# A change to a kernel

A Trainium2 kernel in Tile. Each change is traced through the code before it is run; then its result is given, and at the end why.

## The inputs

From the reference program:

~~~python
D_MODEL = 1024
BATCH = 1
SEQ = 512
DEPTH = 1
DEC_BATCH = 8
DEC_SEQ = 16
PAST_LEN = 1024
CHUNK = 64
N_MEM = 256
EPS = 1e-6
A_HEADS = 8
A_HEAD_DIM = 64
A_WIDTH = A_HEADS * A_HEAD_DIM
A_PAST_CHUNKS = 8
A_WINDOW = A_PAST_CHUNKS * CHUNK
A_BAND = A_WINDOW + CHUNK
A_MAX_REL = 128
A_N_REL = 2 * A_MAX_REL + 1
B_HEADS = 4
B_HEAD_DIM = 128
B_WIDTH = B_HEADS * B_HEAD_DIM
B_CONV = 4
C_HEADS = 16
C_HEAD_DIM = 64
C_INNER = C_HEADS * C_HEAD_DIM
C_GROUPS = 2
C_STATE = 128
C_XBC = C_INNER + 2 * C_GROUPS * C_STATE
C_CONV = 4
X_HEADS = 4
X_HEAD_DIM = D_MODEL // X_HEADS
D_FF = 2816
F_CONV = 3
IN_SPLITS = (3 * A_WIDTH, 3 * B_WIDTH, B_HEADS, B_HEADS, B_WIDTH, C_INNER, C_XBC, C_HEADS, 3 * D_MODEL)
N_IN = 3 * A_WIDTH + 3 * B_WIDTH + 2 * B_HEADS + B_WIDTH + C_INNER + C_XBC + C_HEADS + 3 * D_MODEL
kernel_name = 'hybrid_chunk_stream_encoder_step'
~~~

The reference program's inputs, by name, type and shape:

~~~text
x_prompt: float32 [1, 512, 1024]
x_sample: float32 [8, 16, 1024]
cache_attn_k: float32 [1, 8, 512, 8, 64]
cache_attn_v: float32 [1, 8, 512, 8, 64]
state_b_conv: float32 [1, 8, 3, 1536]
state_b_rec: float32 [1, 8, 4, 128, 128]
state_c_conv: float32 [1, 8, 3, 1536]
state_c_ssm: float32 [1, 8, 16, 64, 128]
state_ffn_conv: float32 [1, 8, 2, 2816]
cache_mem_k: float32 [1, 8, 256, 4, 256]
cache_mem_v: float32 [1, 8, 256, 4, 256]
mem_prompt: float32 [1, 256, 1024]
norm_mix: float32 [1, 1024]
w_in: float32 [1, 1024, 9240]
a_rel_bias: float32 [1, 257, 8]
b_conv_w: float32 [1, 4, 1536]
b_a_log: float32 [1, 4]
b_dt_bias: float32 [1, 4]
b_norm: float32 [1, 128]
c_conv_w: float32 [1, 4, 1536]
c_conv_b: float32 [1, 1536]
c_dt_bias: float32 [1, 16]
c_a_log: float32 [1, 16]
c_d: float32 [1, 16]
c_norm: float32 [1, 1024]
w_br_a: float32 [1, 512, 1024]
w_br_b: float32 [1, 512, 1024]
w_br_c: float32 [1, 1024, 1024]
w_out: float32 [1, 1024, 1024]
norm_x: float32 [1, 1024]
norm_mem: float32 [1, 1024]
wx_q: float32 [1, 1024, 1024]
wx_k: float32 [1, 1024, 1024]
wx_v: float32 [1, 1024, 1024]
wx_o: float32 [1, 1024, 1024]
norm_ffn: float32 [1, 1024]
w_up: float32 [1, 1024, 5632]
f_conv_w: float32 [1, 3, 2816]
f_conv_b: float32 [1, 2816]
w_down: float32 [1, 2816, 1024]
norm_final: float32 [1024]
~~~

## The kernel

This version passes the check below. Parts that the changes do not touch are left out, as marked.

~~~python
from contextlib import ExitStack
import concourse.bass as bass
import concourse.tile as tile
from concourse import mybir
from concourse.masks import make_identity
F32 = mybir.dt.float32
F32R = mybir.dt.float32r
I32 = mybir.dt.int32
AF = mybir.ActivationFunctionType
ALU = mybir.AluOpType
AX = mybir.AxisListType
PSUM = bass.MemoryType.PSUM
DRAM = bass.MemoryType.DRAM
P = 128
D = 1024
NK = 8
NT = 5
TOK = 640
HALF = 320
FF = 2816
NFF = 22
EPS = 1e-6
NEG = -3.0e38
FA, FS, FB, FC, FP, FX = 0.4, 0.8, 0.9, 1.5, 1.4, 0.75
NGA = 4
LS, LC, LX = 2, 2, 3
SKA = 2
MAGIC = float(0x5F3759DF)
NU = 38
NQ = 18
NW = 6
NS = 32
class Enc:
    def __init__(self, ctx, tc, I, O):
        self.tc, self.nc, self.I, self.O = tc, tc.nc, I, O
        e = ctx.enter_context
        self.cst = e(tc.tile_pool(name="cst", bufs=1))
        self.xp4 = e(tc.tile_pool(name="xp4", bufs=4))
        self.up = e(tc.tile_pool(name="up", bufs=NU))
        self.wp = e(tc.tile_pool(name="wp", bufs=NW))
        self.qp = e(tc.tile_pool(name="qp", bufs=NQ))
        self.xpp = e(tc.tile_pool(name="xpp", bufs=2))
        self.sm = e(tc.tile_pool(name="sm", bufs=NS))
        self.ps = e(tc.tile_pool(name="ps", bufs=2, space=PSUM))
        self.dr = e(tc.tile_pool(name="dr", bufs=1, space=DRAM))
        self.n = 0
        self.units, self.posts, self.done, self.credit = [], [], set(), 0.0
    def nm(self, s):
        self.n += 1
        return f"{s}{self.n}"
    def U(self, s, dt=F32, shape=(P, TOK)):
        return self.up.tile(list(shape), dt, name=self.nm(s), tag="U")
    def Q(self, s):
        return self.qp.tile([P, P], F32, name=self.nm(s), tag="Q")
    def SM(self, s, shape, dt=F32):
        return self.sm.tile(list(shape), dt, name=self.nm(s), tag="sm")
    def C(self, s, shape, dt=F32):
        return self.cst.tile(list(shape), dt, name=s, tag=s)
    def PD(self, s):
        return self.ps.tile([P, 2, 512], F32, name=self.nm(s), tag="D", bufs=2)
    def PP(self, s):
        return self.ps.tile([P, 512], F32, name=self.nm(s), tag="P", bufs=4)
    def add(self, name, gen, after=()):
        self.units.append((name, gen, set(after)))
    def tick(self):
        self.posts = [g for g in self.posts if next(g, self) is not self]
    def step(self):
        if not self.units or not self.units[0][2] <= self.done:
            return None
        name, gen, _ = self.units[0]
        for us in gen:
            return us
        while self.posts:
            self.tick()
        self.done.add(name)
        self.units.pop(0)
        return 0.0
    def pump(self, us):
        self.credit += us
        while self.credit > 0:
            c = self.step()
            if c is None:
                self.credit = 0.0
                break
            self.credit -= c
    def need(self, *names):
        for name in names:
            while name not in self.done:
                assert self.step() is not None, name
    def drive(self, gen, k=1.0):
        for us in gen:
            self.pump(us * k)
    def weave(self, *gens, lead=0):
        gens = list(gens)
        for _ in range(lead):
# ... lines 96 to 106 left out
    def fmj(self, wk, X, post, m=P, c=0, nm="fm", split=False):
        ps = self.PD(nm)
        wk = wk() if callable(wk) else wk
        n = len(wk)
        X = X() if callable(X) else X
# ... lines 112 to 122 left out
        if g is not None and next(g, self) is not self:
            self.posts.append(g)
    def tmj(self, wk, X, cb, tiles=range(NT), nm="tm", t0=0):
        wk = wk()
        n = len(wk)
        tiles = list(tiles)
        for i in range(0, len(tiles), 2):
            ps = self.PD(nm)
            pair = tiles[i:i + 2]
            for j, t in enumerate(pair):
                for k in range(n):
                    wh, wl = wk[k]
                    xh, xl = X[k]
                    s = slice((t - t0) * P, (t - t0 + 1) * P)
                    for p, (a, b) in enumerate(((xh, wh), (xl, wh), (xh, wl))):
                        self.mm(ps[:, j, :256], a[:, s], b,
                                start=(k == 0 and p == 0), stop=(k == n - 1 and p == 2))
                    if k % 2:
                        yield 0.64
            self.tick()
            cb(pair, ps)
    def load2(self, out, in_):
        self.nc.sync.dma_start(out, in_)
    def mm(self, out, lhsT, rhs, start=True, stop=True):
        self.nc.tensor.matmul(out, lhsT=lhsT, rhs=rhs, start=start, stop=stop)
    def tr(self, out, in_):
        b = in_.base_partition() if callable(in_.base_partition) else in_.base_partition
        k = in_.shape[0]
        self.nc.tensor.transpose(out, in_, self.ident[b:b + k, b:b + k])
    def tt(self, out, a, b, op, eng=None):
        (eng or self.nc.vector).tensor_tensor(out, a, b, op=op)
    def stt(self, out, a, s, b, op0, op1):
        self.nc.vector.scalar_tensor_tensor(out, a, s, b, op0=op0, op1=op1)
    def act(self, out, in_, f=AF.Copy, **kw):
        self.nc.scalar.activation(out, in_, f, **kw)
    def load(self, out, in_):
        self.nc.sync.dma_start(out, in_)
    def store(self, out, in_):
        self.nc.sync.dma_start(out, in_)
    def split(self, h, l, x, eng=None):
        self.act(h, x)
        self.tt(l, x, h.bitcast(F32), ALU.subtract, eng)
    def rsqrt(self, v_in, scale, eps, post=1.0):
        nc, n = self.nc, v_in.shape[1]
# ... lines 167 to 173 left out
        for _ in range(3):
# ... lines 175 to 180 left out
            return r
        return y
    def sumsq(self, x, acc):
        n = x.shape[1]
        junk = self.Q("junk") if n <= P else self.U("junk", shape=(P, n))
        self.act(junk[:, :n], x, AF.Square, accum_out=acc)
    def weights(self, w, c0, width, k0, nk):
        per = 1024 // P // (width // P) if width >= P else 8
        out = []
        for a in range(0, nk, per):
            n = min(per, nk - a)
            raw = self.wp.tile([P, per, width], F32, name=self.nm("raw"), tag="raw", bufs=2,
                               padded_shape=None)
            src = w[(k0 + a) * P:(k0 + a + n) * P, c0:c0 + width]
            self.load(raw[:, :n, :], src.rearrange("(k p) c -> p k c", p=P))
            out += self.split_w(raw, n, width)
        return out
    def split_w(self, raw, n, width):
        out = []
        half = max(1, raw.shape[1] // 2)
        for b in range(0, n, half):
            m = min(half, n - b)
            h = self.wp.tile([P, half, width], F32R, name=self.nm("wh"), tag="wh")
            l = self.wp.tile([P, half, width], F32R, name=self.nm("wl"), tag="wl")
            x = raw[:, b:b + m, :]
            self.act(h[:, :m, :], x)
            self.last_l = self.nc.gpsimd.tensor_tensor(l[:, :m, :], x, h[:, :m, :].bitcast(F32), op=ALU.subtract)
            out += [(h[:, i, :], l[:, i, :]) for i in range(m)]
        return out
    def setup(self):
        nc, I = self.nc, self.I
        def ones(name):
            t = self.C(name, [P, P])
            nc.gpsimd.memset(t, 1.0)
            return t
        def keep(t, pattern, base, cm, op=ALU.is_ge):
            v = t
            if len(pattern) == 2:
                v = t.rearrange("p (a b) -> p a b", b=pattern[1][1])
            nc.gpsimd.affine_select(out=v, in_=v, pattern=pattern, compare_op=op, fill=0.0,
                                    base=base, channel_multiplier=cm)
        self.one = ones("one")
        self.mi = ones("mi")
        keep(self.mi, [[1, P]], 0, -1)
        self.ms = ones("ms")
        keep(self.ms, [[-1, P]], -1, 1)
        def block(t, b):
            keep(t, [[-b, P // b], [0, b]], 0, 1)
            keep(t, [[b, P // b], [0, b]], b - 1, -1)
        self.blk = ones("blk")
        block(self.blk, 16)
        self.mi_s = self.C("mi_s", [P, P])
        self.ms_s = self.C("ms_s", [P, P])
        self.tt(self.mi_s, self.mi, self.blk, ALU.mult, nc.gpsimd)
        self.tt(self.ms_s, self.ms, self.blk, ALU.mult, nc.gpsimd)
        self.msr, self.ms_sr = self.C("msr", [P, P], F32R), self.C("ms_sr", [P, P], F32R)
        self.act(self.msr, self.ms)
        self.act(self.ms_sr, self.ms_s)
        self.lvl = []
        prev = self.ident
        for s in (1, 2, 4, 8, 16, 32, 64):
            cur = self.one
            if s < 64:
                cur = self.Q("cb")
                nc.gpsimd.memset(cur, 1.0)
                block(cur, 2 * s)
            m = self.C(f"lvl{s}", [P, P])
            self.tt(m, cur, prev, ALU.subtract, nc.gpsimd)
            self.tt(m, m, self.mi, ALU.mult, nc.gpsimd)
            self.lvl.append(m)
            prev = cur
        nc.gpsimd.tensor_scalar(self.lvl[0], self.lvl[0], -1.0, 1.0, op0=ALU.mult, op1=ALU.mult)
        self.blkc = self.C("blkc", [P, 8])
        nc.gpsimd.memset(self.blkc, 1.0)
        keep(self.blkc, [[-16, 8]], 0, 1)
        keep(self.blkc, [[16, 8]], 15, -1)
        self.par = self.C("par", [P, 2])
        v = self.blkc.rearrange("p (a c) -> p c a", c=2)
        nc.vector.tensor_reduce(self.par, v, axis=AX.X, op=ALU.add)
        va = self.Q("va")
        r = 0
        self.vcol = {}
        for name, ap in (("bcw", I["b_conv_w"][0].rearrange("i (f p) -> (i f) p", p=P)),
                         ("ccw", I["c_conv_w"][0].rearrange("i (f p) -> (i f) p", p=P)),
                         ("ccb", I["c_conv_b"].rearrange("o (f p) -> (o f) p", p=P)),
                         ("cn", I["c_norm"].rearrange("o (f p) -> (o f) p", p=P)),
                         ("bn", I["b_norm"])):
            n = ap.shape[0]
            self.load(va[r:r + n, :], ap)
            self.vcol[name] = (0, r)
            r += n
        vb = self.Q("vb")
        q = 0
        for name, ap in (("fcw", I["f_conv_w"][0].rearrange("i (f p) -> (i f) p", p=P)),
                         ("fcb", I["f_conv_b"].rearrange("o (f p) -> (o f) p", p=P))):
            n = ap.shape[0]
            self.load(vb[q:q + n, :], ap)
            self.vcol[name] = (1, q)
            q += n
        self.vec = []
        for j, (t, n) in enumerate(((va, r), (vb, q))):
            ps = self.PP("vps")
            self.tr(ps[:, :n], t[:n, :])
# ... lines 284 to 288 left out
        for name, n in (("b_dt_bias", 4), ("c_dt_bias", 16), ("b_a_log", 4), ("c_a_log", 16), ("c_d", 16)):
            self.load(self.hp[:, c:c + n], I[name][0].partition_broadcast(P))
            c += n
        self.nega = self.C("nega", [P, 20])
        self.act(self.nega, self.hp[:, 20:40], AF.Exp)
        nc.vector.tensor_single_scalar(self.nega, self.nega, -1.0, op=ALU.mult)
    def vc(self, name, i):
        j, r = self.vcol[name]
        return self.vec[j][:, r + i:r + i + 1]
    def conv_states(self):
        I = self.I
        self.cstate = {}
        for key, name, nf, h in (("b", "state_b_conv", 12, 3), ("c", "state_c_conv", 12, 3),
                                 ("f", "state_ffn_conv", NFF, 2)):
            rows = 8 * h
            dst = self.C(f"st_{key}", [P, nf, rows])
            src = I[name][0].rearrange("b i c -> (b i) c")
            for f0 in range(0, nf, 4):
                n = min(4, nf - f0)
                t = self.U("cs", shape=(P, 512))
                self.load(t[:rows, :n * P], src[:, f0 * P:(f0 + n) * P])
                ps = self.PP("csp")
                for j in range(n):
                    self.tr(ps[:, j * rows:(j + 1) * rows], t[:rows, j * P:(j + 1) * P])
                self.act(dst[:, f0:f0 + n, :], ps[:, :n * rows].rearrange("p (a b) -> p a b", b=rows))
            self.cstate[key] = dst
    def rel_table(self):
        nc = self.nc
        self.relt = self.dr.tile([P, 8, 384], F32, name="relt")
        for i in range(8):
            t = self.U("rel", shape=(P, 384))
            self.load(t[:, 127:384], self.I["a_rel_rev"][i].partition_broadcast(P))
            nc.gpsimd.tensor_copy(t[:, 0:127], t[:, 127:128].broadcast_to([P, 127]))
            self.store(self.relt[:, i, :], t)
    def rel_ap(self, h, nq, c0, n):
        return bass.AP(tensor=self.relt.tensor, offset=self.relt.offset + h * 384 + 127 + c0,
                       ap=[[8 * 384 - 1, nq], [1, n]])
    def grow(self, g):
        out = []
        for j in range(2):
            t = self.U("grow", shape=(P, 512))
            self.load(t, g[j * 512:(j + 1) * 512].partition_broadcast(P))
            out.append(t)
        return out
    def XT(self, nm):
        t = [[self.xp4.tile([P, 4, TOK], F32R, name=self.nm(nm + a), tag="X", bufs=4) for _ in range(2)] for a in "hl"]
        return t, [(t[0][k // 4][:, k % 4, :], t[1][k // 4][:, k % 4, :]) for k in range(NK)]
    def token_norm(self, x, nm):
        nc = self.nc
# ... lines 338 to 350 left out
        for _ in range(3):
# ... lines 352 to 354 left out
    def norm_tile(self, x, g, nm):
        r = self.token_norm(x, nm)
        for j in range(2):
            xn = self.U("xn", shape=(P, 512))
            self.stt(xn, x[j][:, :512], r[:, 0:1], g[j], ALU.mult, ALU.mult)
            ps = self.PP("nps")
            for i in range(4):
                self.tr(ps[:, i * P:(i + 1) * P], xn[:, i * P:(i + 1) * P])
            yield j, ps.rearrange("p (a b) -> p a b", b=P)
    def norm_T(self, x, gain, nm, tiles=range(NT), to=None):
        g = gain
        (H, L), X = to or self.XT(nm)
        for t in tiles:
            s = slice(t * P, (t + 1) * P)
            for j, ps in self.norm_tile(x[t], g, nm):
                self.act(H[j][:, :, s], ps)
                self.tt(L[j][:, :, s], ps, H[j][:, :, s].bitcast(F32), ALU.subtract)
        return X
    def load_x(self, t):
        src = self.I["x_prompt"][0, t * P:(t + 1) * P] if t < 4 else \
            self.I["x_sample"].rearrange("b s d -> (b s) d")
        out = []
        for j in range(2):
            x = self.U("x", shape=(P, 512))
            self.load(x, src[:, j * 512:(j + 1) * 512])
            out.append(x)
        return out
    def conv(self, ps, key, f, hist, taps, bias, lt):
        nc = self.nc
        step = hist + 16
        base = hist + 512
        xp = self.xpp.tile([P, 688], F32, name=self.nm("xp"), tag="xp")
        nc.gpsimd.memset(xp[:, :hist], 0.0)
        smp = xp[:, base:base + 8 * step].rearrange("p (b c) -> p b c", c=step)
        nc.vector.tensor_copy(smp[:, :, :hist], self.cstate[key][:, f, :].rearrange("p (b c) -> p b c", c=hist))
        self.act(xp[:, hist:hist + HALF], ps[:, 0, :HALF])
        self.act(xp[:, hist + HALF:base], ps[:, 1, :192])
        self.act(smp[:, :, hist:], ps[:, 1, 192:HALF].rearrange("p (b c) -> p b c", c=16))
        t, i, nb = lt
        nc.gpsimd.tensor_copy(t[:, i * hist:(i + 1) * hist], xp[:, 512:512 + hist])
        nc.gpsimd.tensor_copy(
            t[:, (nb + 8 * i) * hist:(nb + 8 * i + 8) * hist].rearrange("p (b c) -> p b c", c=hist),
            xp[:, 512 + step:512 + 9 * step].rearrange("p (b c) -> p b c", c=step)[:, :, :hist])
        n = base + 8 * step - hist
        acc = self.xpp.tile([P, 688], F32, name=self.nm("xc"), tag="xc")
# ... lines 400 to 406 left out
    def silu_conv(self, ps, key, f, hist, taps, bias, lt, nm):
        ap, as_ = self.conv(ps, key, f, hist, taps, bias, lt)
        o = self.U(nm)
        os = o[:, 512:].rearrange("p (b c) -> p b c", c=16)
        self.act(o[:, :512], ap, AF.Tanh)
        self.act(os, as_, AF.Tanh)
        self.stt(o[:, :512], o[:, :512], 1.0, ap, ALU.add, ALU.mult)
        self.stt(os, os, 1.0, as_, ALU.add, ALU.mult)
        return o
    def store_conv(self, lt, cols, hist, op, os):
        t, _, nb = lt
        pt = self.PP("cst")
        self.tr(pt[:9 * hist * nb, :P], t[:, :9 * hist * nb])
        o = self.Q("cso")
        self.act(o[:9 * hist * nb, :], pt[:9 * hist * nb, :P])
        s = os[0].rearrange("b i c -> (b i) c")
        for i, c in enumerate(cols):
            self.store(op[0, 0, :, c:c + P], o[i * hist:(i + 1) * hist, :])
            self.store(s[:, c:c + P], o[(nb + 8 * i) * hist:(nb + 8 * i + 8) * hist, :])
    def decays(self, X):
        nc = self.nc
        w = self.I["w_in"][0]
        raw = self.wp.tile([P, 8, 24], F32, name="rawd", tag="raw", bufs=2)
        wv = w.rearrange("(k p) c -> p k c", p=P)
        self.load(raw[:, :, 0:8], wv[:, :, 3072:3080])
        self.load(raw[:, :, 8:24], wv[:, :, 6152:6168])
        h = self.wp.tile([P, 8, 24], F32R, name="rawdh", tag="wh")
        l = self.wp.tile([P, 8, 24], F32R, name="rawdl", tag="wl")
        self.split(h, l, raw, nc.vector)
        yield from self.fmj([(h[:, k, :], l[:, k, :]) for k in range(NK)], X, self.decays_post, m=24, nm="dps")
    def decays_post(self, ps):
# ... lines 438 to 495 left out
        self.dt = self.sp[:, :, 4:20]
    def tr5(self, src, cols=None):
        p1, p2 = self.PP("t5a"), self.PP("t5b")
        for t in range(4):
            self.tr(p1[:, t * P:(t + 1) * P], src(t))
        self.tr(p2[:, :P], src(4))
        return p1, p2
    def gdn_dense(self, h, X):
        nc = self.nc
        w = self.I["w_in"][0]
        bc3 = lambda ap, n: ap.unsqueeze(2).broadcast_to([P, n, P])
        r5 = lambda t: t.rearrange("p (a b) -> p a b", b=P)
        res = self.RB[h] = {}
        lt = self.Q("lt")
        def post(kind):
            f = kind * 4 + h
            def run(ps):
                c = self.silu_conv(ps, "b", f, 3, [self.vc("bcw", i * 12 + f) for i in range(4)], None,
                                   (lt, kind, 3), "bc")
                if kind < 2:
                    res["qk"[kind]] = c
                    if kind == 1:
                        res["kqs"] = self.U("kqs", shape=(P, 8, 2, 16))
                        res["ss"] = self.SM("bss", [P, 2 * NT])
                    nc.gpsimd.tensor_copy(res["kqs"][:, :, 1 - kind, :],
                                          c[:, 512:].rearrange("p (a b) -> p a b", b=16))
                yield
                ss = res["ss"]
                p1, p2 = self.tr5(lambda t: c[:, t * P:(t + 1) * P])
                if kind == 1:
                    o = res["kd"] = self.U("btm")
                    self.act(o[:, :512], p1)
                    self.act(o[:, 512:], p2[:, :P])
                if kind < 2:
                    for t in range(NT):
                        self.sumsq(p1[:, t * P:(t + 1) * P] if t < 4 else p2[:, :P],
                                   ss[:, kind * NT + t:kind * NT + t + 1])
                if kind == 0:
                    r = self.rsqrt(ss, 1.0, EPS)
                    sc = res["sc"] = self.SM("bsc", [P, 5, NT])
                    rq, rk = r[:, :NT], r[:, NT:]
                    self.stt(sc[:, 0, :], ss[:, NT:], EPS, rk, ALU.add, ALU.mult)
                    self.tt(sc[:, 1, :], rk, rk, ALU.mult)
                    self.tt(sc[:, 2, :], sc[:, 1, :], self.kdsc[:, :, h], ALU.mult)
                    self.tt(sc[:, 1, :], sc[:, 1, :], self.beta[:, :, h], ALU.mult)
                    nc.vector.tensor_single_scalar(sc[:, 3, :], rq, P ** -0.5, op=ALU.mult)
                    self.stt(sc[:, 4, :], rq, 1.0 / P ** 2, rq, ALU.mult, ALU.mult)
                if kind < 2:
                    return
                self.store_conv((lt, 0, 3), [j * 512 + h * P for j in range(3)], 3,
                                self.O["b_conv_prompt"], self.O["b_conv_sample"])
                sc = res["sc"]
                self.tt(r5(res["kd"]), r5(res["kd"]), bc3(sc[:, 2, :], NT), ALU.mult, nc.gpsimd)
                o = res["v"] = self.U("btm")
                self.tt(r5(o[:, :512]), r5(p1), bc3(sc[:, 0, 0:4], 4), ALU.mult)
                nc.vector.tensor_scalar(o[:, 512:], p2[:, :P], sc[:, 0, 4:5], None, op0=ALU.mult)
            return run
        def gate(ps):
            gs = self.U("gs")
            gv = gs.rearrange("p (a b) -> p a b", a=2)
            self.act(gv, ps[:, :, :HALF], AF.Tanh, scale=0.5)
            self.stt(gv, gv, 1.0, ps[:, :, :HALF], ALU.add, ALU.mult)
            res["gs"] = gs
        for kind in (1, 0, 2):
            f = kind * 4 + h
            yield from self.fmj(lambda: self.weights(w, 1536 + f * P, P, 0, NK), X, post(kind), nm="bps")
        yield from self.fmj(lambda: self.weights(w, 3080 + h * P, P, 0, NK), X, gate, nm="gps")
    def gdn_solve(self, h):
        nc = self.nc
        R = self.RB[h]
# ... lines 566 to 589 left out
        self.tt(ai[:, 512:], db[:, 512:], self.mi_s, ALU.mult, gp)
        def pair(lf, rf):
            p1, p2 = self.PP("pa"), self.PP("pb")
            for t in range(4):
                self.mm(t5(p1, t), lf(t), rf(t))
            self.mm(p2[:, :P], lf(4), rf(4))
            return p1, p2
# ... lines 597 to 606 left out
        L = self.U("L")
# ... lines 608 to 610 left out
        E = um
        self.tt(r5(E), r5(um), b5(self.lvl[0]), ALU.mult, gp)
        self.tt(r5(E), r5(E), b5(self.ident), ALU.add, gp)
        F = self.U("F")
        Y = self.U("Y")
# ... lines 616 to 642 left out
    def gdn_run(self, h):
        nc, I, O = self.nc, self.I, self.O
        gp = nc.vector
        r5 = lambda t: t.rearrange("p (a b) -> p a b", b=P)
        R = self.RB[h]
# ... lines 648 to 753 left out
    def ssd_pre(self, g, t):
        R = self.RC[g]
# ... lines 756 to 762 left out
        mi, ms = (self.mi_s, self.ms_sr) if smp else (self.mi, self.msr)
        gp = self.nc.gpsimd
        GME = (self.nc.vector, self.nc.gpsimd)
        S = R[t] = {}
# ... lines 767 to 795 left out
    def ssd_run(self, g, t):
        nc, O = self.nc, self.O
        gp = nc.vector
        R = self.RC[g]
# ... lines 800 to 806 left out
        py = self.PP("py")
# ... lines 808 to 841 left out
        nc, I, O = self.nc, self.I, self.O
# ... lines 843 to 856 left out
        src = I["state_c_ssm"][0, :, h0:h0 + 8].rearrange("b (i a) p n -> (a p) b i n", a=2)
# ... lines 858 to 895 left out
    def z_gate(self, g, X):
        w = self.I["w_in"][0]
        ys = self.ys[g]
        for q in range(2):
            def cb(pair, ps):
                n = len(pair)
                zt = self.U("zt", shape=(P, 2, 256))
                self.act(zt[:, :n, :], ps[:, :n, :256], AF.Tanh, scale=0.5)
                self.stt(zt[:, :n, :], zt[:, :n, :], 1.0, ps[:, :n, :256], ALU.add, ALU.mult)
                for j, t in enumerate(pair):
                    yv = ys[t][:, q * 256:(q + 1) * 256]
                    self.tt(yv, yv, zt[:, j, :], ALU.mult)
            yield from self.tmj(lambda: self.weights(w, 3592 + (2 * g + q) * 256, 256, 0, NK), X, cb)
    def c_norm(self, ys):
# ... lines 910 to 917 left out
        Y = []
# ... lines 919 to 935 left out
    def gates(self, X, gcol, tgs, mts):
        w = self.I["w_in"][0]
        for mt in mts:
            def run(ps):
                tg = tgs[mt] = self.U("tg")
                self.act(tg.rearrange("p (a b) -> p a b", a=2), ps[:, :, :HALF], AF.Tanh, scale=0.5)
            yield from self.fmj(lambda: self.weights(w, gcol + mt * P, P, 0, NK), X, run, nm="gps")
    def branch(self, X, Y, wbr, gcol, tgs, first):
        ahead = max(len(tgs), 1)
        yield from self.gates(X, gcol, tgs, range(len(tgs), ahead))
        Y = Y()
        nk = len(Y)
        for mt in range(NK):
            yield from self.gates(X, gcol, tgs, range(mt + ahead, min(mt + ahead + 1, NK)))
            def run(ps):
                tg = tgs.pop(mt)
                tv = tg.rearrange("p (a b) -> p a b", a=2)
                self.stt(tv, tv, 1.0, ps[:, :, :HALF], ALU.add, ALU.mult)
                if first:
                    self.m.append(tg)
                else:
                    self.tt(self.m[mt], self.m[mt], tg, ALU.add)
            if nk == 8:
                wk, c = (lambda: self.weights(wbr, mt * P, P, 0, 8)), 0
            else:
                if mt % 2 == 0:
                    pair = self.weights(wbr, mt * P, 256, 0, nk)
                wk, c = pair, (mt % 2) * P
            yield from self.fmj(wk, Y, run, c=c, nm="pps")
    def halves(self, ys):
        out = []
        for y in ys:
            h, l = self.U("yh", F32R), self.U("yl", F32R)
            self.split(h, l, y)
            out.append((h, l))
        return out
    def attn_v(self, X):
        w = self.I["w_in"][0]
        O = self.O
        V = self.V = [self.U("V", shape=(P, 512)) for _ in range(NT)]
        for c in range(2):
            def cb(pair, ps):
                for j, t in enumerate(pair):
                    self.act(V[t][:, c * 256:(c + 1) * 256], ps[:, j, :256])
            yield from self.tmj(lambda: self.weights(w, 1024 + c * 256, 256, 0, NK), X, cb)
        for t in range(4):
            self.store(O["attn_v_prompt"][0, 0].rearrange("s h d -> s (h d)")[t * P:(t + 1) * P], V[t])
        self.store(O["attn_v_sample"][0].rearrange("b s h d -> (b s) (h d)"), V[4])
    def attn_dense(self, p, X):
        nc, O = self.nc, self.O
        w = self.I["w_in"][0]
        qk = self.QK[p] = []
        if p == 0:
            self.qbd = [self.U("qbd", shape=(P, 2, 8, 32)) for _ in range(2)]
            for i in range(2):
                nc.gpsimd.memset(self.qbd[i], 0.0)
            self.ksm = self.U("ksm", shape=(P, 4, P))
        def post(j):
            def run(ps):
                t = self.U("aqk")
                self.act(t.rearrange("p (a b) -> p a b", a=2), ps[:, :, :HALF], scale=(0.125 if j == 0 else 1.0))
                qk.append(t)
                if j == 0:
                    for h in range(2):
                        nc.vector.tensor_copy(self.qbd[p // 2][64 * h:64 * h + 64, p % 2, :, 16 * h:16 * h + 16],
                                              t[64 * h:64 * h + 64, 512:].rearrange("p (a b) -> p a b", b=16))
                    return
                nc.vector.tensor_copy(self.ksm[:, p, :], t[:, 512:])
                yield
                p1, p2 = self.tr5(lambda i: t[:, i * P:(i + 1) * P])
                kt = self.U("ktm")
                self.act(kt[:, :512], p1)
                self.act(kt[:, 512:], p2[:, :P])
                dst = O["attn_k_prompt"][0, 0].rearrange("s h d -> s (h d)")[:, p * P:(p + 1) * P]
                self.store(dst.rearrange("(t p) c -> p t c", p=P), kt[:, :512].rearrange("p (t c) -> p t c", c=P))
                self.store(O["attn_k_sample"][0].rearrange("b s h d -> (b s) (h d)")[:, p * P:(p + 1) * P], kt[:, 512:])
            return run
        for j in range(2):
            yield from self.fmj(lambda: self.weights(w, j * 512 + p * P, P, 0, NK), X, post(j), nm="aps")
    def softmax(self, e, n, negm, mask=None):
        nc = self.nc
        ss = self.SM("esum", [P, 1])
        self.act(e, e, AF.Exp, bias=negm, accum_out=ss)
        rs = self.SM("ers", [P, 1])
        nc.vector.reciprocal(rs, ss)
        nc.vector.tensor_scalar(e, e, rs, None, op0=ALU.mult)
    def prompt_bias(self, p):
        nc = self.nc
        out = []
        for h in range(2):
            b = self.U("bias", shape=(P, 512))
            self.load(b[:, 256:], self.rel_ap(2 * p + h, P, 0, 256))
            nc.gpsimd.tensor_copy(b[:, 0:256], b[:, 256:257].broadcast_to([P, 256]))
            nc.vector.memset(b[0:64, 448:512], NEG)
            out.append(b)
        return out
    def attn_prompt(self):
        nc = self.nc
        V = self.V
# ... lines 1035 to 1083 left out
    def attn_sample(self):
        nc, I = self.nc, self.I
# ... lines 1086 to 1172 left out
        for b in range(8):
            yield from self.weave(*([scores(b + 1)] if b < 7 else []), out(b), lead=LS if b < 7 else 0)
    def add_proj(self, w, X, x, k0=0, nk=NK, nm="ap", tiles=range(NT), t0=0):
        for c in range(4):
            def cb(pair, ps):
                for j, t in enumerate(pair):
                    xv = x[t][c // 2][:, (c % 2) * 256:(c % 2) * 256 + 256]
                    self.tt(xv, xv, ps[:, j, :256], ALU.add)
            yield from self.tmj(lambda: self.weights(w, c * 256, 256, k0, nk), X, cb, tiles=tiles, nm=nm, t0=t0)
    def mem_norm(self):
        g = self.grow(self.I["norm_mem"][0])
        T = [[self.U("mT" + a, F32R, (P, 2, 256)) for _ in range(4)] for a in "hl"]
        for t in range(2):
            x = []
            for j in range(2):
                x.append(self.U("mx", shape=(P, 512)))
                self.load(x[j], self.I["mem_prompt"][0, t * P:(t + 1) * P, j * 512:(j + 1) * 512])
            s = slice(t * P, (t + 1) * P)
            for j, ps in self.norm_tile(x, g, "mem"):
                for i in range(2):
                    self.act(T[0][2 * j + i][:, :, s], ps[:, 2 * i:2 * i + 2, :])
                for i in range(2):
                    self.tt(T[1][2 * j + i][:, :, s], ps[:, 2 * i:2 * i + 2, :],
                            T[0][2 * j + i][:, :, s].bitcast(F32), ALU.subtract)
        self.MX = [(T[0][k // 2][:, k % 2, :], T[1][k // 2][:, k % 2, :]) for k in range(NK)]
    def mem_kv(self):
        I, O = self.I, self.O
        res = []
        for name, w in (("mem_k_prompt", I["wx_k"][0]), ("mem_v_prompt", I["wx_v"][0])):
            T = [[self.U("mkv", shape=(P, 512)) for _ in range(2)] for _ in range(2)]
            res.append(T)
            dst = O[name][0, 0].rearrange("s h d -> s (h d)")
            for c in range(4):
                def cb(pair, ps):
                    for j, t in enumerate(pair):
                        self.act(T[t][c // 2][:, (c % 2) * 256:(c % 2) * 256 + 256], ps[:, j, :256])
                        if c % 2:
                            self.store(dst[t * P:(t + 1) * P, (c // 2) * 512:(c // 2 + 1) * 512], T[t][c // 2])
                yield from self.tmj(lambda: self.weights(w, c * 256, 256, 0, NK), self.MX, cb, tiles=range(2))
            if w is I["wx_v"]:
                break
            if len(res) == 1:
                K = T
                self.KT = []
        for h in range(4):
            pt = self.PP("mkt")
            for dd in range(2):
                f = 2 * h + dd
                for kt in range(2):
                    self.tr(pt[:, dd * 256 + kt * P:dd * 256 + (kt + 1) * P],
                            K[kt][f // 4][:, (f % 4) * P:(f % 4 + 1) * P])
            o = self.U("mKT", shape=(P, 512))
            self.act(o, pt)
            self.KT.append(o)
        self.MV = res[1]
# ... lines 1228 to 1272 left out
    def cross_sample(self, b, q, OX, S):
        nc, I = self.nc, self.I
# ... lines 1275 to 1279 left out
        R = {}
        def fetch(b):
            K = S["K", b] = []
            for kt in range(2):
                k = [self.U("xck", shape=(P, 512)) for _ in range(2)]
                for i in range(2):
                    self.load2(k[i], ck[b, kt][:, i * 512:(i + 1) * 512])
                K.append(k)
        def scores():
            if b == 0:
                fetch(0)
            K = S["K", b]
# ... lines 1292 to 1358 left out
    def ffn(self, x, X):
        I, O = self.I, self.O
        wu, wd = I["w_up"][0], I["w_down"][0]
        lt = None
        for f0, n in ((0, 8), (8, 8), (16, 6)):
            H = []
            for f in range(f0, f0 + n):
                nb = 4 if f < 20 else 2
                if f % 4 == 0:
                    lt = self.Q("lt")
                s = []
                def gate(ps, f=f, lt=lt, nb=nb, s=s):
                    s.append(self.silu_conv(ps, "f", f, 2, [self.vc("fcw", i * NFF + f) for i in range(3)],
                                            self.vc("fcb", f), (lt, f % 4, nb), "fs"))
                    yield
                    if f % 4 == nb - 1:
                        self.store_conv((lt, 0, nb), [(f - f % 4 + i) * P for i in range(nb)], 2,
                                        O["ffn_conv_prompt"], O["ffn_conv_sample"])
                def up(ps, s=s):
                    t = s[0]
                    sv = t.rearrange("p (a b) -> p a b", a=2)
                    self.tt(sv, sv, ps[:, :, :HALF], ALU.mult)
                    h, l = self.U("hh", F32R), self.U("hl", F32R)
                    self.split(h, l, t)
                    H.append((h, l))
                first = f == 0
                yield from self.fmj(lambda: self.weights(wu, FF + f * P, P, 0, NK), X, gate, nm="fps", split=first)
                yield from self.fmj(lambda: self.weights(wu, f * P, P, 0, NK), X, up, nm="ups", split=first)
            yield from self.add_proj(wd, H, x, k0=f0, nk=n, nm="dn")
    def final(self, x):
        O = self.O
        g = self.grow(self.I["norm_final"])
        for t in range(NT):
            r = self.token_norm(x[t], "fin")
            dst = O["y_prompt"][0, t * P:(t + 1) * P] if t < 4 else O["y_sample"].rearrange("b s d -> (b s) d")
            for j in range(2):
                self.stt(x[t][j], x[t][j], r[:, 0:1], g[j], ALU.mult, ALU.mult)
                self.store(dst[:, j * 512:(j + 1) * 512], x[t][j])
    def run(self):
        I = self.I
        all_ = lambda gen: [None for _ in gen]
        x0 = [self.load_x(0)]
        g = self.grow(I["norm_mix"][0])
        x0 += [self.load_x(t) for t in range(1, NT)]
        self.ident = self.C("ident", [P, P])
        make_identity(self.nc, self.ident)
        X = self.norm_T(x0, g, "xT")
        self.m, self.YA, self.V = [], [], None
        self.QK, self.RB, self.RC, self.YB = {}, {}, {}, {}
        self.ys = [[None] * NT for _ in range(2)]
        w3 = 6168
        self.add("V", self.attn_v(X))
        self.add("A0", self.attn_dense(0, X))
        self.need("V")
        with self.tc.issue_after(self.last_l.ins):
            self.setup()
        self.rel_table()
        self.add("dec", self.decays(X))
        for p in range(1, 4):
            self.add(f"A{p}", self.attn_dense(p, X))
        self.need("A0", "dec")
        self.conv_states()
        self.add("G0", self.gdn_dense(0, X))
        self.add("G1", self.gdn_dense(1, X))
        ta, tb, tc = {}, {}, {}
        self.add("GA", self.gates(X, w3, ta, range(NGA)))
        self.add("BA", self.branch(X, lambda: self.halves(self.YA), I["w_br_a"][0], w3, ta, True), after=("A",))
        self.add("G2", self.gdn_dense(2, X))
        self.add("G3", self.gdn_dense(3, X))
        self.add("S0", self.ssd_dense(0, X))
        self.add("BB", self.branch(X, lambda: self.halves([self.YB[h] for h in range(4)]), I["w_br_b"][0],
                                   w3 + 1024, tb, False), after=("B",))
        self.add("S1", self.ssd_dense(1, X))
        self.add("Z0", self.z_gate(0, X), after=("C0",))
# ... lines 1433 to 1444 left out
        self.drive(self.ssd_pre(*seq[0]))
        for i, (g, t) in enumerate(seq):
            nxt = seq[i + 1:i + 2]
            if nxt and nxt[0][0] == 1:
# ... lines 1449 to 1455 left out
        self.add("GC", self.gates(X, w3 + 2048, tc, range(2)))
        self.add("BC", self.branch(X, lambda: self.c_norm(self.ys), I["w_br_c"][0], w3 + 2048, tc, False))
        self.need("BC")
        M = []
        for mt in range(NK):
            h, l = self.U("mh", F32R), self.U("ml", F32R)
            self.act(h, self.m[mt], scale=0.5)
            self.stt(l, self.m[mt], 0.5, h.bitcast(F32), ALU.mult, ALU.subtract)
            M.append((h, l))
        x = [self.load_x(t) for t in range(NT)]
        self.mem_norm()
        all_(self.add_proj(I["w_out"][0], M, x))
        self.add("MK", self.mem_kv())
        X = self.norm_T(x, self.grow(I["norm_x"][0]), "cT")
        self.need("MK")
        q = []
        def q_dense(f):
            def run(ps):
                t = self.U("xq")
                self.act(t.rearrange("p (a b) -> p a b", a=2), ps[:, :, :HALF], scale=0.0625)
                q.append(t)
            yield from self.fmj(lambda: self.weights(I["wx_q"][0], f * P, P, 0, NK), X, run, nm="qps")
        for f in range(NK):
            self.add(f"q{f}", q_dense(f))
        _, OX = self.XT("ox")
        OS = [[self.U("os" + a, F32R, (P, 4, P)) for _ in range(2)] for a in "hl"]
        OS = [(OS[0][k // 4][:, k % 4, :], OS[1][k // 4][:, k % 4, :]) for k in range(NK)]
        S = {}
        self.add("WP", self.add_proj(I["wx_o"][0], OX, x, tiles=range(4)), after=("XP",))
        cur = None
        for i in range(12):
            if i < 4:
                self.need(f"q{2 * i}", f"q{2 * i + 1}")
                nxt = self.cross_prompt(i, q, OX)
            else:
                nxt = self.cross_sample(i - 4, q, OS, S)
            self.drive(self.weave(nxt[0], *([cur[1]] if cur else []), lead=LX if i > 4 else 1))
            cur = nxt
            if i == 4:
                self.done.add("XP")
        self.drive(cur[1])
        self.need("WP")
        self.add("WS", self.add_proj(I["wx_o"][0], OS, x, tiles=(4,), t0=4))
        to = self.XT("fT")
        g = self.grow(I["norm_ffn"][0])
        X = self.norm_T(x, g, "fT", range(4), to)
        self.need("WS")
        self.norm_T(x, g, "fT", (4,), to)
        all_(self.ffn(x, X))
        self.final(x)
_INS = ['x_prompt', 'x_sample', 'cache_attn_k', 'cache_attn_v', 'state_b_conv', 'state_b_rec', 'state_c_conv',
        'state_c_ssm', 'state_ffn_conv', 'cache_mem_k', 'cache_mem_v', 'mem_prompt', 'norm_mix', 'w_in',
        'a_rel_rev', 'b_conv_w', 'b_a_log', 'b_dt_bias', 'b_norm', 'c_conv_w', 'c_conv_b', 'c_dt_bias',
        'c_a_log', 'c_d', 'c_norm', 'w_br_a', 'w_br_b', 'w_br_c', 'w_out', 'norm_x', 'norm_mem', 'wx_q', 'wx_k',
        'wx_v', 'wx_o', 'norm_ffn', 'w_up', 'f_conv_w', 'f_conv_b', 'w_down', 'norm_final']
_OUTS = [
    ("y_prompt", (1, 512, 1024)), ("y_sample", (8, 16, 1024)),
    ("attn_k_prompt", (1, 1, 512, 8, 64)), ("attn_v_prompt", (1, 1, 512, 8, 64)),
    ("b_conv_prompt", (1, 1, 3, 1536)), ("b_rec_prompt", (1, 1, 4, 128, 128)),
    ("c_conv_prompt", (1, 1, 3, 1536)), ("c_ssm_prompt", (1, 1, 16, 64, 128)),
    ("ffn_conv_prompt", (1, 1, 2, 2816)),
    ("mem_k_prompt", (1, 1, 256, 4, 256)), ("mem_v_prompt", (1, 1, 256, 4, 256)),
    ("attn_k_sample", (1, 8, 16, 8, 64)), ("attn_v_sample", (1, 8, 16, 8, 64)),
    ("b_conv_sample", (1, 8, 3, 1536)), ("b_rec_sample", (1, 8, 4, 128, 128)),
    ("c_conv_sample", (1, 8, 3, 1536)), ("c_ssm_sample", (1, 8, 16, 64, 128)),
    ("ffn_conv_sample", (1, 8, 2, 2816)),
]
def build(tc, I, O):
    with ExitStack() as ctx:
        Enc(ctx, tc, I, O).run()
def kernel(**inputs):
# ... lines 1527 to 1534 left out
    arrays, I, O = {}, {}, {}
    for name in _INS:
        a = _np.ascontiguousarray(inputs[name])
        arrays[f"in_{name}_dram"] = a
        I[name] = nc.dram_tensor(f"in_{name}_dram", a.shape, _mybir.dt.from_np(a.dtype), kind="ExternalInput").ap()
    for i, (name, shape) in enumerate(_OUTS):
        O[name] = nc.dram_tensor(f"out_{i}_dram", shape, F32, kind="ExternalOutput").ap()
# ... lines 1542 to 1546 left out
~~~

## The check

Each version is built for the chip and then run in the instruction-level simulator with its race detector on. The run must end, and the outputs must be finite and agree with the reference within bounds. A version can fail by a data race, a semaphore race, a deadlock, NaN or inf, wrong values, a read of memory that it has not written, or a refusal by the build. The simulator fills memory that was never written with NaN and refuses most reads of bytes that still belong to an earlier tile. Tile gives a tile its slot at its first write; tiles of one tag take their slots in the order in which the code first writes them, while other ready work may be reordered; a deadlock over slots is found when the kernel is built.

## Change 1, to the kernel above

~~~diff
--- before.py
+++ after.py
@@ -184,58 +184,68 @@
         n = x.shape[1]
         junk = self.Q("junk") if n <= P else self.U("junk", shape=(P, n))
         self.act(junk[:, :n], x, AF.Square, accum_out=acc)
-    def weights(self, w, c0, width, k0, nk):
-        per = 1024 // P // (width // P) if width >= P else 8
+    def weights(self, w, c0, width, k0, nk, engs=None):
+        per = 8 * P // width
         out = []
         for a in range(0, nk, per):
             n = min(per, nk - a)
-            raw = self.wp.tile([P, per, width], F32, name=self.nm("raw"), tag="raw", bufs=2,
-                               padded_shape=None)
-            src = w[(k0 + a) * P:(k0 + a + n) * P, c0:c0 + width]
-            self.load(raw[:, :n, :], src.rearrange("(k p) c -> p k c", p=P))
-            out += self.split_w(raw, n, width)
+            out += self.split_w(self.raw(w, c0, width, k0 + a, n), n, width, engs)
         return out
-    def split_w(self, raw, n, width):
+    def raw(self, w, c0, width, k0, n):
+        raw = self.wp.tile([P, 8 * P // width, width], F32, name=self.nm("raw"), tag="raw", bufs=2)
+        src = w[k0 * P:(k0 + n) * P, c0:c0 + width]
+        self.load(raw[:, :n, :], src.rearrange("(k p) c -> p k c", p=P))
+        return raw
+    def split_w(self, raw, n, width, engs=None):
         out = []
-        half = max(1, raw.shape[1] // 2)
+        half = raw.shape[1] // 2
         for b in range(0, n, half):
             m = min(half, n - b)
             h = self.wp.tile([P, half, width], F32R, name=self.nm("wh"), tag="wh")
             l = self.wp.tile([P, half, width], F32R, name=self.nm("wl"), tag="wl")
             x = raw[:, b:b + m, :]
             self.act(h[:, :m, :], x)
-            self.last_l = self.nc.gpsimd.tensor_tensor(l[:, :m, :], x, h[:, :m, :].bitcast(F32), op=ALU.subtract)
+            eng = engs[b // half] if engs else self.nc.gpsimd
+            self.tt(l[:, :m, :], x, h[:, :m, :].bitcast(F32), ALU.subtract, eng)
             out += [(h[:, i, :], l[:, i, :]) for i in range(m)]
         return out
-    def setup(self):
-        nc, I = self.nc, self.I
-        def ones(name):
-            t = self.C(name, [P, P])
-            nc.gpsimd.memset(t, 1.0)
-            return t
-        def keep(t, pattern, base, cm, op=ALU.is_ge):
-            v = t
-            if len(pattern) == 2:
-                v = t.rearrange("p (a b) -> p a b", b=pattern[1][1])
-            nc.gpsimd.affine_select(out=v, in_=v, pattern=pattern, compare_op=op, fill=0.0,
-                                    base=base, channel_multiplier=cm)
-        self.one = ones("one")
-        self.mi = ones("mi")
-        keep(self.mi, [[1, P]], 0, -1)
-        self.ms = ones("ms")
-        keep(self.ms, [[-1, P]], -1, 1)
-        def block(t, b):
-            keep(t, [[-b, P // b], [0, b]], 0, 1)
-            keep(t, [[b, P // b], [0, b]], b - 1, -1)
-        self.blk = ones("blk")
-        block(self.blk, 16)
+    def ones(self, name):
+        t = self.C(name, [P, P])
+        self.nc.gpsimd.memset(t, 1.0)
+        return t
+    def keep(self, t, pattern, base, cm):
+        v = t
+        if len(pattern) == 2:
+            v = t.rearrange("p (a b) -> p a b", b=pattern[1][1])
+        self.nc.gpsimd.affine_select(out=v, in_=v, pattern=pattern, compare_op=ALU.is_ge, fill=0.0,
+                                     base=base, channel_multiplier=cm)
+    def block(self, t, b):
+        self.keep(t, [[-b, P // b], [0, b]], 0, 1)
+        self.keep(t, [[b, P // b], [0, b]], b - 1, -1)
+    def masks(self):
+        nc = self.nc
+        self.one = self.ones("one")
+        self.mi = self.ones("mi")
+        self.keep(self.mi, [[1, P]], 0, -1)
+        self.ms = self.ones("ms")
+        self.keep(self.ms, [[-1, P]], -1, 1)
+        self.blk = self.ones("blk")
+        self.block(self.blk, 16)
         self.mi_s = self.C("mi_s", [P, P])
         self.ms_s = self.C("ms_s", [P, P])
         self.tt(self.mi_s, self.mi, self.blk, ALU.mult, nc.gpsimd)
         self.tt(self.ms_s, self.ms, self.blk, ALU.mult, nc.gpsimd)
+        self.blkc = self.C("blkc", [P, 8])
+        nc.gpsimd.memset(self.blkc, 1.0)
+        self.keep(self.blkc, [[-16, 8]], 0, 1)
+        self.keep(self.blkc, [[16, 8]], 15, -1)
+    def levels(self):
+        nc = self.nc
         self.msr, self.ms_sr = self.C("msr", [P, P], F32R), self.C("ms_sr", [P, P], F32R)
         self.act(self.msr, self.ms)
         self.act(self.ms_sr, self.ms_s)
+        self.par = self.C("par", [P, 2])
+        nc.vector.tensor_reduce(self.par, self.blkc.rearrange("p (a c) -> p c a", c=2), axis=AX.X, op=ALU.add)
         self.lvl = []
         prev = self.ident
         for s in (1, 2, 4, 8, 16, 32, 64):
@@ -243,20 +253,15 @@
             if s < 64:
                 cur = self.Q("cb")
                 nc.gpsimd.memset(cur, 1.0)
-                block(cur, 2 * s)
+                self.block(cur, 2 * s)
             m = self.C(f"lvl{s}", [P, P])
             self.tt(m, cur, prev, ALU.subtract, nc.gpsimd)
             self.tt(m, m, self.mi, ALU.mult, nc.gpsimd)
             self.lvl.append(m)
             prev = cur
         nc.gpsimd.tensor_scalar(self.lvl[0], self.lvl[0], -1.0, 1.0, op0=ALU.mult, op1=ALU.mult)
-        self.blkc = self.C("blkc", [P, 8])
-        nc.gpsimd.memset(self.blkc, 1.0)
-        keep(self.blkc, [[-16, 8]], 0, 1)
-        keep(self.blkc, [[16, 8]], 15, -1)
-        self.par = self.C("par", [P, 2])
-        v = self.blkc.rearrange("p (a c) -> p c a", c=2)
-        nc.vector.tensor_reduce(self.par, v, axis=AX.X, op=ALU.add)
+    def params(self):
+        nc, I = self.nc, self.I
         va = self.Q("va")
         r = 0
         self.vcol = {}
@@ -313,13 +318,11 @@
                 self.act(dst[:, f0:f0 + n, :], ps[:, :n * rows].rearrange("p (a b) -> p a b", b=rows))
             self.cstate[key] = dst
     def rel_table(self):
-        nc = self.nc
         self.relt = self.dr.tile([P, 8, 384], F32, name="relt")
-        for i in range(8):
-            t = self.U("rel", shape=(P, 384))
-            self.load(t[:, 127:384], self.I["a_rel_rev"][i].partition_broadcast(P))
-            nc.gpsimd.tensor_copy(t[:, 0:127], t[:, 127:128].broadcast_to([P, 127]))
-            self.store(self.relt[:, i, :], t)
+        t = self.U("rel", shape=(8, 384))
+        self.load(t[:, 127:384], self.I["a_rel_rev"])
+        self.nc.vector.tensor_copy(t[:, 0:127], t[:, 127:128].broadcast_to([8, 127]))
+        self.store(self.relt.rearrange("q h c -> h q c"), t.unsqueeze(1).broadcast_to([8, P, 384]))
     def rel_ap(self, h, nq, c0, n):
         return bass.AP(tensor=self.relt.tensor, offset=self.relt.offset + h * 384 + 127 + c0,
                        ap=[[8 * 384 - 1, nq], [1, n]])
@@ -363,13 +366,14 @@
             yield j, ps.rearrange("p (a b) -> p a b", b=P)
     def norm_T(self, x, gain, nm, tiles=range(NT), to=None):
         g = gain
-        (H, L), X = to or self.XT(nm)
+        to = to or self.XT(nm)
+        (H, L), X = to
         for t in tiles:
             s = slice(t * P, (t + 1) * P)
             for j, ps in self.norm_tile(x[t], g, nm):
                 self.act(H[j][:, :, s], ps)
                 self.tt(L[j][:, :, s], ps, H[j][:, :, s].bitcast(F32), ALU.subtract)
-        return X
+        return to
     def load_x(self, t):
         src = self.I["x_prompt"][0, t * P:(t + 1) * P] if t < 4 else \
             self.I["x_sample"].rearrange("b s d -> (b s) d")
@@ -969,18 +973,18 @@
             self.split(h, l, y)
             out.append((h, l))
         return out
-    def attn_v(self, X):
-        w = self.I["w_in"][0]
+    def attn_v(self, X, wks):
         O = self.O
         V = self.V = [self.U("V", shape=(P, 512)) for _ in range(NT)]
-        for c in range(2):
-            def cb(pair, ps):
-                for j, t in enumerate(pair):
-                    self.act(V[t][:, c * 256:(c + 1) * 256], ps[:, j, :256])
-            yield from self.tmj(lambda: self.weights(w, 1024 + c * 256, 256, 0, NK), X, cb)
-        for t in range(4):
-            self.store(O["attn_v_prompt"][0, 0].rearrange("s h d -> s (h d)")[t * P:(t + 1) * P], V[t])
-        self.store(O["attn_v_sample"][0].rearrange("b s h d -> (b s) (h d)"), V[4])
+        for pair in ((0, 1), (2, 3), (4,)):
+            for c in range(2):
+                def cb(pair, ps):
+                    for j, t in enumerate(pair):
+                        self.act(V[t][:, c * 256:(c + 1) * 256], ps[:, j, :256])
+                yield from self.tmj(lambda: wks[c], X, cb, tiles=pair)
+            for t in pair:
+                self.store(O["attn_v_prompt"][0, 0].rearrange("s h d -> s (h d)")[t * P:(t + 1) * P] if t < 4 else
+                           O["attn_v_sample"][0].rearrange("b s h d -> (b s) (h d)"), V[t])
     def attn_dense(self, p, X):
         nc, O = self.nc, self.O
         w = self.I["w_in"][0]
@@ -1399,25 +1403,34 @@
         all_ = lambda gen: [None for _ in gen]
         x0 = [self.load_x(0)]
         g = self.grow(I["norm_mix"][0])
-        x0 += [self.load_x(t) for t in range(1, NT)]
+        w = I["w_in"][0]
+        raws = [self.raw(w, 1024, 256, 4 * a, 4) for a in range(2)]
+        x0 += [self.load_x(t) for t in (1, 2)]
         self.ident = self.C("ident", [P, P])
         make_identity(self.nc, self.ident)
-        X = self.norm_T(x0, g, "xT")
+        self.masks()
+        X = self.norm_T(x0, g, "xT", (0, 1, 2))
+        wv = [[], []]
+        wv[0] = [a for r in raws for a in self.split_w(r, 4, 256)]
+        wv[1] = self.weights(w, 1280, 256, 0, NK)
+        x0 += [self.load_x(t) for t in (3, 4)]
+        self.norm_T(x0, g, "xT", (3, 4), X)
+        X = X[1]
         self.m, self.YA, self.V = [], [], None
         self.QK, self.RB, self.RC, self.YB = {}, {}, {}, {}
         self.ys = [[None] * NT for _ in range(2)]
         w3 = 6168
-        self.add("V", self.attn_v(X))
+        self.add("V", self.attn_v(X, wv))
         self.add("A0", self.attn_dense(0, X))
         self.need("V")
-        with self.tc.issue_after(self.last_l.ins):
-            self.setup()
+        self.params()
         self.rel_table()
         self.add("dec", self.decays(X))
         for p in range(1, 4):
             self.add(f"A{p}", self.attn_dense(p, X))
         self.need("A0", "dec")
         self.conv_states()
+        self.levels()
         self.add("G0", self.gdn_dense(0, X))
         self.add("G1", self.gdn_dense(1, X))
         ta, tb, tc = {}, {}, {}
@@ -1466,7 +1479,7 @@
         self.mem_norm()
         all_(self.add_proj(I["w_out"][0], M, x))
         self.add("MK", self.mem_kv())
-        X = self.norm_T(x, self.grow(I["norm_x"][0]), "cT")
+        _, X = self.norm_T(x, self.grow(I["norm_x"][0]), "cT")
         self.need("MK")
         q = []
         def q_dense(f):
@@ -1498,7 +1511,7 @@
         self.add("WS", self.add_proj(I["wx_o"][0], OS, x, tiles=(4,), t0=4))
         to = self.XT("fT")
         g = self.grow(I["norm_ffn"][0])
-        X = self.norm_T(x, g, "fT", range(4), to)
+        _, X = self.norm_T(x, g, "fT", range(4), to)
         self.need("WS")
         self.norm_T(x, g, "fT", (4,), to)
         all_(self.ffn(x, X))
~~~

### Trace

1. Hunks in order.
   - `weights` and `raw`: the tile `raw` (pool `wp`, tag "raw", bufs=2) moves to a helper. `per` becomes `8 * P // width`.
   - `split_w`: `half = raw.shape[1] // 2`, an engine choice, and no `last_l`. Tags "wh" and "wl".
   - `setup` is cut into `ones`, `keep`, `block`, `masks`, `levels` and `params`. Pool `cst`, tag "Q", one PSUM tag "P" use.
   - `rel_table`: one tile of shape (8, 384), tag "U", and one broadcast store into `relt`.
   - `norm_T` returns `to` rather than `X`.
   - `attn_v`: takes `wks`; the pair loop is outside and the column loop inside. PSUM tag "D", tag "U" for `V`.
   - `run`: raws are loaded early, weights for both column blocks are split before `attn_v`, `x0` is loaded in pieces, and `levels` comes after `conv_states`. Two further `norm_T` callers unpack a pair.

2. `weights` arithmetic. Width 128 gives `per` = 8 and width 256 gives 4. The old formula gives 1024//128//1 = 8 and 1024//128//2 = 4. The raw tile is [P, 4, 256] or [P, 8, 128], 4096 bytes per partition either way. The sizes agree, so no shape or space change comes from here.

3. `split_w` arithmetic. For width 256, `raw.shape[1]` is 4 and `half` is 2. With n = 4 the loop takes b = 0 and b = 2, so each raw yields two "wh" tiles and two "wl" tiles, each [P, 2, 256] and holding two values of k. `engs` is None at every printed call, so `eng` is `self.nc.gpsimd`, subtracting SBUF from SBUF. That operand placement is legal, since GpSimd is barred only from PSUM.

4. Masks. `mi`, `ms`, `blk`, `mi_s`, `ms_s` and `blkc` are written in `masks`, before `levels` reads `self.ms`, `self.ms_s`, `self.blkc` and `self.mi`. `self.ident` is made before `masks` and is read in `levels` as `prev = self.ident`. `msr`, `ms_sr`, `par` and `lvl` now appear only after `need("A0", "dec")`. Does `decays_post` read one of them? Its body is left out, so this is not decided here. The printed readers of `lvl`, `ms_sr` and `msr` are in `gdn_solve` and `ssd_pre`, which run from units added later or driven later.

5. `params` defines `nc, I` and starts with `va`. The lines between the transposes and `self.hp` are partly left out. It runs after `need("V")` and before "dec" is added, the same place as `setup` had. `hp` and `nega` therefore still exist for "dec".

6. `rel_table`. The load writes `t[:, 127:384]`, 8 by 257, from `a_rel_rev`. VectorE fills columns 0 to 126 from column 127, so all 384 columns of 8 partitions are written before the store. The store's source keeps dim 0 as the 8 partitions and adds a step-0 dim of 128. The destination view is h, q, c, with each DRAM element named once. The Trainium skill's DMA page allows a source to repeat and forbids a repeated destination. The content equals the old one: row q, head h holds the same 384 values. This closes in values.

7. `norm_T` return. First call: `X = self.norm_T(x0, g, "xT", (0, 1, 2))` is `((H, L), list)`. The second call passes it as `to`, writes columns of tiles 3 and 4, and then `X = X[1]` is the list of eight pairs. The "cT" and "fT" callers unpack with `_, X`. At the second call `x0` has five entries, so `x[3]` and `x[4]` exist.

8. Lambda binding in `attn_v`. `lambda: wks[c]` is called at the first line of `tmj`, while c is still current. `cb` reads c when called inside the same iteration. Pair (4,) gives `pair[0] = 4` and slice 512:640. Values are right if the program runs.

9. Slot counts for "wh". The pool is `self.tc.tile_pool(name="wp", bufs=NW)` with `NW = 6`; no hunk changes it. The "wh" and "wl" tiles pass no `bufs`, so each tag has 6 slots. In the old code one column block was split inside `tmj` and consumed fully before the next, 4 tiles alive at a time per block. Now `wv[0]` comes from two raws: wh1 (k 0,1), wh2 (k 2,3), wh3 (k 4,5), wh4 (k 6,7). `wv[1]` comes from two more raws: wh5 (k 0,1), wh6 (k 2,3), wh7 (k 4,5), wh8 (k 6,7). Eight tiles of six slots are asked for.

10. Is one of wh1 to wh4 released before wh7 must be written? A tile is released after its last accessor. `wv[0]` is read in pair (0,1), pair (2,3) and pair (4,) with c = 0. The last reader of wh1 is thus the matmul for tile 4, c = 0. So wh7's first write waits for that matmul. The same holds for "wl".

11. Can that matmul run early? Its output is a "D" tile, `bufs=2`. The D tiles are first written in code order: D1 (pair 01, c0), D2 (pair 01, c1), D3 (pair 23, c0), D4 (pair 23, c1), D5 (tile 4, c0), D6 (tile 4, c1).
    - D1 completes with `wv[0]`, is read by `cb` and is released.
    - D2 is first written with wh5 (k = 0), goes through wh6 (k = 3), then needs wh7 at k = 4. It holds one slot.
    - D3 takes the other slot, completes with `wv[0]` and is released.
    - D4 takes that slot, runs k = 0 to 3 and needs wh7. It holds the second slot.
    - D5 finds no slot. It may not be written before D4.

12. The cycle: wh7's write waits for the release of wh1; that release waits for the matmul of D5; D5 waits for a "D" slot; the slots are held by D2 and D4; both wait for wh7. Does reordering break it? The most generous reordering was used above, with tiles 3 and 4 normalised past the stalled write, and it still closes. A stricter order only stops sooner: if ACT keeps code order, the wh7 write `self.act(h[:, :m, :], x)` stalls ACT before the norm of tiles 3 and 4, which feeds pair (2,3).

13. Does something else free a slot? The "raw" tag is no help: raw3 takes raw1's slot after its split, and raw4 takes raw2's. "P" and "U" tiles are not part of the cycle. Nothing printed releases wh1 to wh4 before the tile 4, c0 matmuls, since all four are read in each of the three pairs.

14. Remaining places. The removed `issue_after(self.last_l.ins)` only ordered setup on GpSimd behind the last subtract; the data dependences remain with Tile. No printed line still reads `last_l`.

15. Weighing. The `decays_post` question rests on unseen lines and is set aside. The slot cycle is certain on every schedule: 8 live "wh" tiles against 6 slots, with both "D" slots held by half-finished sums. The forecast is a deadlock over slots, reported when the kernel is built.

Verdict before the run: it deadlocks (chance of passing: 4 in 100).

### Result

The version deadlocked.

~~~text
DeadlockException: Deadlock detected!
Tile xp536_2413 (needed by I-2414, InstMemset from kernel.py::391) is waiting for a slot of tag 'xp' of pool 'xpp' (bufs=2); all of that tag's slots are held by xp436_2048, xp490_2235.
Tile wh62_272 (needed by I-274, InstActivation from kernel.py::157) is waiting for a slot of tag 'wh' of pool 'wp' (bufs=6); all of that tag's slots are held by wh48_244, wh50_248, wh52_252, wh54_256, wh57_262, wh59_266.
Tile raw119_730 (needed by I-731, InstDMACopy from kernel.py::159) is waiting for a slot of tag 'raw' of pool 'wp' (bufs=2); all of that tag's slots are held by raw112_667, raw61_270.
Tile tm101_577 (needed by I-578, InstMatmult from kernel.py::147) is waiting for a slot of tag 'D' of pool 'ps' (bufs=2); all of that tag's slots are held by tm100_524, tm98_420.
If the tiles on a line above must be live at the same time, raise bufs= for their tag or give some of them another tag.
  line 1555, in kernel: with _tile.TileContext(nc) as tc:
~~~

## Trying a fix

Steps 9 to 12 found it: wh62 is the seventh "wh" tile against bufs=6, tm98 and tm100 hold both "D" slots, and tm101 waits behind them. This repair holds eight pairs; tag "U" takes the second column's without a bigger pool.

~~~diff
--- before.py
+++ after.py
@@ -197,11 +197,11 @@
         self.load(raw[:, :n, :], src.rearrange("(k p) c -> p k c", p=P))
         return raw
-    def split_w(self, raw, n, width, engs=None):
+    def split_w(self, raw, n, width, engs=None, own=False):
         out = []
         half = raw.shape[1] // 2
         for b in range(0, n, half):
             m = min(half, n - b)
-            h = self.wp.tile([P, half, width], F32R, name=self.nm("wh"), tag="wh")
-            l = self.wp.tile([P, half, width], F32R, name=self.nm("wl"), tag="wl")
+            h, l = [self.U(s, F32R, (P, half, width)) if own else
+                    self.wp.tile([P, half, width], F32R, name=self.nm(s), tag=s) for s in ("wh", "wl")]
             x = raw[:, b:b + m, :]
             self.act(h[:, :m, :], x)
@@ -1413,5 +1413,5 @@
         wv = [[], []]
         wv[0] = [a for r in raws for a in self.split_w(r, 4, 256)]
-        wv[1] = self.weights(w, 1280, 256, 0, NK)
+        wv[1] = [a for k in (0, 4) for a in self.split_w(self.raw(w, 1280, 256, k, 4), 4, 256, own=True)]
         x0 += [self.load_x(t) for t in (3, 4)]
         self.norm_T(x0, g, "xT", (3, 4), X)
~~~

Column 0 then holds four of six "wh" and "wl" slots, column 1 eight of 38 "U" slots, so no split waits for tile 4's matmul and every "D" sum can finish. Each [P, 2, 256] tile takes 2048 of a slot's 2560 bytes. The five V tiles and the inputs still fit beside them, and no pool grows. The risk is a second fault behind the deadlock, perhaps in the broadcast store of rel_table; a pass is likely. Chance of passing: 86 in 100.

The patched version passed the check.

The run confirms the cause: with column 1's eight tiles on tag "U", the build ends and the outputs agree. The patch cures the fault and keeps both columns split ahead of the pair loop. It gives up eight "U" slots until column 1's last matmuls on tile 4. One clause of the try is too wide: a split of a later unit, such as that of the second block of `attn_dense`, can still wait for tile 4's column 0 matmuls, but those matmuls do not wait for it. The other hunks were not tested alone, and the patched version was not run on a chip.

## Why change 1 failed

The deciding rule is the one stated under "The check": a tile gets its slot at its first write, and tiles of one tag are first written in code order. No reordering can therefore put tile 4's sum ahead of the stalled ones. Before the change the column loop was outside and `tmj` called `self.weights` itself, so four "wh" and four "wl" tiles served a column and had their last use before the pair loop ended.

On a chip. The build stops while the instructions are being ordered, so no program exists and nothing reaches a chip.

The trace in hindsight. The forecast was right. Steps 9 to 12 decided it and hold. The message also fits the generous order of step 12, in which tile 3 is normalised past the stalled write of wh62 and pair (2, 3) starts.

Step 4 left open whether `decays_post`, which is left out, reads a mask made in `levels`. The patched version keeps `levels` after `need("A0", "dec")` and passes, so the check meets no such read. Steps 6 and 7 concern `rel_table` and `norm_T`, which the patch leaves alone and which raised no objection in the passing run.

To carry over. When a change prefetches several weight blocks and swaps the loop order so that each block is read until the last output tile, count the tiles alive per tag against its `bufs`. A count above `bufs` alone only makes the later first write wait. It deadlocks when the release depends on that write, here because half-finished accumulations hold every PSUM slot that the releasing matmuls need.
